# A change to a kernel

A Trainium2 kernel in Tile. Each change is traced through the code before it is run; then its result is given, and at the end why.

## The inputs

From the reference program:

~~~python
D_MODEL = 1024
BATCH = 1
SEQ = 256
DEPTH = 1
MEM_LEN = 256
MIX_WIDTH = 768
N_BRANCHES = 3
RNN_BLOCKS = 8
RNN_BLOCK = MIX_WIDTH // RNN_BLOCKS
RNN_CONV = 4
LRU_C = 8.0
GLA_HEADS = 4
GLA_DK = MIX_WIDTH // 2 // GLA_HEADS
GLA_DV = MIX_WIDTH // GLA_HEADS
GLA_LOW_RANK = 16
GLA_NORMALIZER = 16.0
GLA_CHUNK = 64
MEM_HEADS = 4
MEM_HEAD_DIM = MIX_WIDTH // MEM_HEADS
D_FF = 3 * D_MODEL
FFN_CONV = 3
EPS = 1e-6
IN_SPLITS = (MIX_WIDTH, GLA_HEADS * GLA_DK, GLA_HEADS * GLA_DK, GLA_HEADS * GLA_DV,
             GLA_HEADS * GLA_DV, GLA_LOW_RANK, MEM_HEADS * MEM_HEAD_DIM, N_BRANCHES * D_MODEL)
N_IN = sum(IN_SPLITS)
ATTN_HEADS = 6
ATTN_HEAD_DIM = 64
ATTN_WIDTH = ATTN_HEADS * ATTN_HEAD_DIM
MOBA_BLOCK = 256
MOBA_TOPK = 3
MOBA_QUERY_CHUNK = 64
SSD_HEADS = 6
SSD_HEAD_DIM = 64
SSD_WIDTH = SSD_HEADS * SSD_HEAD_DIM
SSD_GROUPS = 2
SSD_STATE = 128
SSD_CONV = 4
SSD_CHUNK = 128
XBC_WIDTH = SSD_WIDTH + 2 * SSD_GROUPS * SSD_STATE
POOL_WINDOWS = (2, 4, 8, 16)
def setup_inputs(seed=0):
    out = dict(first_inputs(seed))
    for name, value in second_inputs(seed + 1).items():
        if name != "x":
            out[name + "_2"] = value
    return out
def setup_inputs(seed=0):
    import zlib
    import numpy as np
    out = dict(_drawn_inputs(seed))
    spreads = {}
    factors = {'norm_mix': 2.878,
     'rg_b_a': 64.0,
     'rg_b_x': 64.0,
     'gla_b_decay': 8.0,
     'gla_norm': 6.715,
     'mem_norm': 8.0,
     'norm_ffn': 8.668,
     'ffn_conv_b': 26.43,
     'conv_b_2': 3.969,
     'rnn_conv_b': 8.0}
    for name, (base, spread) in spreads.items():
        noise = np.random.default_rng([zlib.crc32(name.encode()), seed]).standard_normal(out[name].shape)
        drawn = base * np.exp(spread * noise) if base else spread * noise
        out[name] = __import__('jax').numpy.asarray(drawn.astype(out[name].dtype))
    for name, factor in factors.items():
        out[name] = (out[name] * factor).astype(out[name].dtype)
    return out
~~~

## The kernel

This version passes the check below. Parts that the changes do not touch are left out, as marked.

~~~python
from contextlib import ExitStack
import numpy as np
import concourse.bass as bass
import concourse.tile as tile
from concourse import mybir
from concourse._compat import with_exitstack
F32 = mybir.dt.float32
F32R = mybir.dt.float32r
U32 = mybir.dt.uint32
I32 = mybir.dt.int32
AF = mybir.ActivationFunctionType
ALU = mybir.AluOpType
AX = mybir.AxisListType
P = 128
D = 1024
S = 256
KT = D // P
MIX = 768
MT = MIX // P
DK = 96
DV = 192
NH = 4
DFF = 3072
NF = DFF // P
FF2 = 2816
NF2 = FF2 // P
EPS = 1e-6
PAR_COLS = [
# ... lines 29 to 36 left out
POFF = {}
# ... lines 38 to 41 left out
NPAR = _o
CST_COLS = [("ident", 128), ("tri", 128), ("gmask", 128)]
COFF = {}
# ... lines 45 to 48 left out
NCST = _o
NCST2 = 128 + 512 + 256
RG_PAIRS = [(g * 3 + a, g * 3 + b) for g in range(2)
            for a, b in ((0, 0), (1, 0), (0, 1), (1, 1), (2, 1), (1, 2), (2, 2))]
BR_ORDER = (2, 0, 1)
IN2_ORDER = ("xbc3", "qk2_0", "xbc0", "qk2_1", "xbc1", "qk2_2", "vz0", "xbc2", "vz1", "pool", "vz2")
LAG = 3
def ffn_plan(up, dn, nf):
    plan = []
    for m in range(nf):
        plan.append((f"{up}{m}", KT, 256))
        if m % 2 == 1 and m // 2 >= LAG - 1:
            plan.append((f"{dn}{m // 2 - LAG + 1}", 2, 1024))
    return plan + [(f"{dn}{c}", 2, 1024) for c in range(nf // 2 - LAG + 1, nf // 2)]
# ... lines 63 to 85 left out
WOFF, WTOT = wplan()
# ... lines 87 to 89 left out
def build(ctx: ExitStack, tc: tile.TileContext, ins: dict, out: bass.AP, taps=None):
    nc = tc.nc
    act, dve, pool, pe = nc.scalar, nc.vector, nc.gpsimd, nc.tensor
    W = ins["w"]
    wrp = ctx.enter_context(tc.tile_pool(name="wrp", bufs=3))
    whp = ctx.enter_context(tc.tile_pool(name="whp", bufs=5))
    wlp = ctx.enter_context(tc.tile_pool(name="wlp", bufs=5))
    cp = ctx.enter_context(tc.tile_pool(name="cp", bufs=1))
    sp = ctx.enter_context(tc.tile_pool(name="sp", bufs=1))
    tp = ctx.enter_context(tc.tile_pool(name="tp", bufs=6))
    sm = ctx.enter_context(tc.tile_pool(name="sm", bufs=1))
    psp = ctx.enter_context(tc.tile_pool(name="psp", bufs=4, space=bass.MemoryType.PSUM))
    aup = ctx.enter_context(tc.tile_pool(name="aup", bufs=4, space=bass.MemoryType.PSUM))
    cnt = [0]
    def uid(p):
        cnt[0] += 1
        return f"{p}_{cnt[0]}"
    def t2(shape=None, dt=F32):
        return tp.tile(shape or [P, 512], dt, tag="t2", name=uid("t2"))
    def slot(tag, shape, dt=F32):
        return sp.tile(shape, dt, tag=tag, name=uid(tag))
    def small(shape):
        n = uid("sm")
        return sm.tile(shape, F32, tag=n, name=n)
    def bank(shape=None):
        return psp.tile(shape or [P, 2, 256], F32, tag="ps", name=uid("ps"))
    def aux(shape=None):
        return aup.tile(shape or [P, 2, 256], F32, tag="aux", name=uid("aux"))
    def tap(name, ap):
        if taps is not None and name in taps:
            nc.gpsimd.dma_start(taps[name], ap)
    def split(dst_h, dst_l, src, scale=None):
        if scale is None:
            act.activation(dst_h, src, AF.Copy)
            dve.tensor_tensor(dst_l, src, dst_h.bitcast(F32), op=ALU.subtract)
        else:
            act.activation(dst_h, src, AF.Identity, scale=scale)
            dve.scalar_tensor_tensor(dst_l, src, scale, dst_h.bitcast(F32),
                                     op0=ALU.mult, op1=ALU.subtract)
# ... lines 129 to 132 left out
    AHEAD = 3
    def emit_half(parts=1, between=None):
# ... lines 135 to 139 left out
        if i == 0:
            raws[name] = wrp.tile([P, 2048], F32, tag="raw", name=uid("raw"))
            if parts == 1:
                nc.sync.dma_start(raws[name][:, :n], src)
        raw = raws[name]
        wh = whp.tile([P, 1024], F32R, tag="wh", name=uid("wh"))
        wl = wlp.tile([P, 1024], F32R, tag="wl", name=uid("wl"))
# ... lines 147 to 157 left out
    def load_w(name, i):
        q = halves.index((name, i))
        while nxt[0] < min(q + AHEAD + 1, len(halves)):
            emit_half()
        return loaded.pop((name, i))
    def mm3(o, lh, ll, rh, rl, start, stop, skip=False):
        pe.matmul(o, lh, rh, start=start, stop=False, skip_group_check=skip)
        pe.matmul(o, lh, rl, start=False, stop=False, skip_group_check=skip)
        pe.matmul(o, ll, rh, start=False, stop=stop, skip_group_check=skip)
    def chunk_T(name, x, nk=KT, nm=2):
        ps = bank()
        for i in range(2):
            wh, wl = load_w(name, i)
            for m in range(nm):
                c = slice(m * P, (m + 1) * P)
                for k in range(nk // 2):
                    kk = i * (nk // 2) + k
                    mm3(ps[:, m, :], wh[:, k, c], wl[:, k, c], x[0][:, kk, :], x[1][:, kk, :],
                        kk == 0 and m == 0, kk == nk - 1, skip=True)
        return ps
    def chunk_tok(name, x, nk=KT):
        ps = bank()
        for i in range(2):
            wh, wl = load_w(name, i)
            for t in range(2):
                c = slice(t * P, (t + 1) * P)
                for k in range(nk // 2):
                    kk = i * (nk // 2) + k
                    mm3(ps[:, t, :], x[0][:, kk, c], x[1][:, kk, c], wh[:, k, :], wl[:, k, :],
                        kk == 0 and t == 0, kk == nk - 1, skip=True)
        return ps
    ones = cp.tile([P, P], F32, name="ones")
    dve.memset(ones, 1.0)
    par = cp.tile([P, NPAR], F32, name="par")
    nc.scalar.dma_start(par[:, :16], ins["par"][:, :16])
    warm = cp.tile([P, 1], F32, name="warm")
    act.activation(warm, ones[:, 0:1], AF.Identity)
    wps = aup.tile([P, P], F32, tag="aux", name="wps")
    for _ in range(12):
        pe.matmul(wps, ones, ones, start=True, stop=True)
    memr = slot("R1", [P, KT, S])
    xT = slot("R0", [P, KT, S])
    cst = cp.tile([P, NCST], F32, name="cst")
    def pv(name, i=0, n=1, rows=P):
        o, c = POFF[name]
        return par[:rows, o + i:o + i + n]
    def cv(name):
        o, c = COFF[name]
        return cst[:, o:o + c]
    ident, tri = cv("ident"), cv("tri")
    class Ssq:
        def __init__(self, scales=None):
            self.acc = None
            self.scales = scales
        def add(self, pair, src):
            sq = t2()
            if self.scales is None:
                act.activation(sq, src, AF.Square)
            else:
                for i in range(2):
                    act.activation(sq[:, i * 256:(i + 1) * 256], src[:, i * 256:(i + 1) * 256],
                                   AF.Square, scale=self.scales(2 * pair + i))
            if self.acc is None:
                self.acc = sq
            else:
                pool.tensor_tensor(self.acc, self.acc, sq, op=ALU.add)
            if pair == 3:
                pool.tensor_tensor(self.acc[:, :256], self.acc[:, :256], self.acc[:, 256:], op=ALU.add)
        def total(self):
            ps = aux([P, 2])
            for t in range(2):
                pe.matmul(ps[:, t:t + 1], self.acc[:, t * P:(t + 1) * P], ones[:, 0:1],
                          start=True, stop=True)
            return ps
    def wide(tag, rows=P):
        return sm.tile([rows, 256], F32, tag=tag, name=uid(tag))
    def mean_eps(src, n, dst=None):
        v = dst if dst is not None else small(src.shape)
        dve.tensor_scalar(v, src, 1.0 / n, EPS, op0=ALU.mult, op1=ALU.add)
        return v
    def rsqrt(v):
        y, h, t = small(v.shape), small(v.shape), small(v.shape)
        dve.tensor_scalar(y.bitcast(I32), v.bitcast(I32), -0.5, 1597463007.0, op0=ALU.mult, op1=ALU.add)
        dve.tensor_tensor(h, y, y, op=ALU.mult)
        dve.tensor_tensor(h, h, v, op=ALU.mult)
        dve.tensor_scalar(h, h, -0.5, 1.5, op0=ALU.mult, op1=ALU.add)
        dve.tensor_tensor(y, y, h, op=ALU.mult)
        dve.tensor_tensor(h, y, y, op=ALU.mult)
        dve.tensor_tensor(h, h, v, op=ALU.mult)
        dve.tensor_scalar(t, h, 0.375, -1.25, op0=ALU.mult, op1=ALU.add)
        dve.tensor_tensor(t, t, h, op=ALU.mult)
        dve.scalar_tensor_tensor(y, t, 1.875, y, op0=ALU.add, op1=ALU.mult)
        return y
    def widen(r, tag):
        ps = aux([P, 256])
        for t in range(2):
            pe.matmul(ps[:, t * P:(t + 1) * P], r[:, t:t + 1].to_broadcast([P, P]), ident,
                      start=True, stop=True)
        w = wide(tag)
        act.activation(w, ps, AF.Copy)
        return w
    def bc2(bc):
        return bc[:, None, :].to_broadcast([P, 2, 256])
    def flat(ap):
        return ap.rearrange("p a b -> p (a b)")
# ... lines 263 to 265 left out
    def mem_part(i):
        nc.sync.dma_start(memr[:, 2 * i:2 * i + 2, :], ins["memT"][:, 2 * i:2 * i + 2, :])
        for k in (2 * i, 2 * i + 1):
            split(mh[:, k, :], ml[:, k, :], memr[:, k, :], pv("g_mem", k))
    emit_half(2, mem_part)
    emit_half(2, mem_part)
    emit_half(2)
    emit_half(2)
    nc.sync.dma_start(cst, ins["cst"])
    emit_half()
    for i in range(2):
        nc.sync.dma_start(xT[:, 4 * i:4 * i + 4, :], ins["xT"][:, 4 * i:4 * i + 4, :])
    nc.sync.dma_start(par[:, 16:], ins["par"][:, 16:])
    c0 = chunk_T("memk0", m)
    sm_ = Ssq()
    for i in range(4):
        sm_.add(i, flat(memr[:, 2 * i:2 * i + 2, :]))
    c1 = chunk_T("memk1", m)
    rm_tok = rsqrt(mean_eps(sm_.total(), D))
    xh = slot("H0", [P, KT, S], F32R)
    xl = slot("H1", [P, KT, S], F32R)
    h = (xh, xl)
    sx = Ssq()
    for i in range(4):
        for k in (2 * i, 2 * i + 1):
            split(xh[:, k, :], xl[:, k, :], xT[:, k, :], pv("g_mix", k))
        sx.add(i, flat(xT[:, 2 * i:2 * i + 2, :]))
    c2 = chunk_T("memk2", m)
    rm = widen(rm_tok, "nA")
    lanes = [[], []]
    def step(n=1):
        for _ in range(n):
            for ln in lanes:
                while ln:
                    try:
                        next(ln[0])
                        break
                    except StopIteration:
                        ln.pop(0)
    def drain_bg():
        while any(lanes):
            step()
    mk = slot("M0", [P, MT, S])
    mv = slot("M2", [P, 2, MIX])
    mq = slot("M1", [P, MT, S])
    def evac_T(dst, ps, bc):
        dve.tensor_tensor(dst, ps, bc2(bc), op=ALU.mult)
    def evac_tok(dst, j, ps, rt, func=AF.Identity):
        for t in range(2):
            act.activation(dst[:, t, j * 256:(j + 1) * 256], ps[:, t, :], func, scale=rt[:, t:t + 1])
    for j, ps in enumerate((c0, c1, c2)):
# ... lines 317 to 326 left out
    def log1p_exp_neg_abs(dst, x, shape):
# ... lines 328 to 331 left out
        act.activation(e, e, AF.Exp, scale=-1.0)
# ... lines 333 to 337 left out
        for c in (15, 13, 11, 9, 7, 5, 3):
            dve.scalar_tensor_tensor(dst, dst, 1.0 / c, s2, op0=ALU.add, op1=ALU.mult)
        dve.scalar_tensor_tensor(dst, dst, 1.0, s, op0=ALU.add, op1=ALU.mult)
        dve.tensor_scalar(dst, dst, 2.0, None, op0=ALU.mult)
    log1p_exp_neg_abs(c8, lam, [P, 6])
    dve.scalar_tensor_tensor(c8, lam, 0.0, c8, op0=ALU.min, op1=ALU.subtract)
    dve.tensor_scalar(nc8, c8, -8.0, None, op0=ALU.mult)
    dve.tensor_scalar(c8, c8, 8.0, None, op0=ALU.mult)
    def pieces(hd):
        return (((0, 0, 128), (1, 0, 64)), ((1, 64, 128), (2, 0, 128)),
                ((3, 0, 128), (4, 0, 64)), ((4, 64, 128), (5, 0, 128)))[hd]
    outc = [None, None]
    def mem_attention():
        sc = DV ** -0.5
        prs = (slot("GQ", [P, 2, 2, 256]), slot("GK", [P, 2, 2, 256]))
        yield
        for hd in range(NH):
            pr = prs[hd // 2][:, hd % 2]
            ps = aux()
            for q in range(2):
                for i, (f, r0, r1) in enumerate(pieces(hd)):
                    pe.matmul(ps[:, q, :], mq[r0:r1, f, q * P:(q + 1) * P], mk[r0:r1, f, :],
                              start=i == 0, stop=i == 1)
            mx = small([P, 2])
            dve.tensor_reduce(mx, ps, axis=AX.X, op=ALU.max)
            dve.tensor_scalar(mx, mx, -sc, None, op0=ALU.mult)
            su = small([P, 2])
            for q in range(2):
                act.activation(pr[:, q, :], ps[:, q, :], AF.Exp, scale=sc, bias=mx[:, q:q + 1],
                               accum_out=su[:, q:q + 1])
            dve.reciprocal(su, su)
            for q in range(2):
                dve.tensor_scalar(pr[:, q, :], pr[:, q, :], su[:, q:q + 1], None, op0=ALU.mult)
            if hd % 2 == 1:
                yield
        yield
        och = slot("M0", [P, MT, S], F32R)
        ocl = slot("M1", [P, MT, S], F32R)
        outc[0], outc[1] = och, ocl
        pts = []
        for hd in range(NH):
            pr = prs[hd // 2][:, hd % 2]
            pt = aux()
            for mt in range(2):
                for q in range(2):
                    pe.transpose(pt[:, mt, q * P:(q + 1) * P], pr[:, q, mt * P:(mt + 1) * P], ident)
            pts.append(t2([P, 2, 256]))
            act.activation(pts[-1], pt, AF.Copy)
        yield
        pvb = None
        for hd in range(NH):
            d0 = 0
            for f, r0, r1 in pieces(hd):
                if r0 == 0 and f % 2 == 0:
                    pvb = aux()
                ps = pvb[:, f % 2, :]
                for mt in range(2):
                    pe.matmul(ps[r0:r1, :], mv[:, mt, hd * DV + d0:hd * DV + d0 + r1 - r0],
                              pts[hd][:, mt, :], start=mt == 0, stop=mt == 1)
                d0 += r1 - r0
                if r1 == P and f % 2 == 1:
                    split(och[:, f - 1:f + 1, :], ocl[:, f - 1:f + 1, :], pvb)
        yield
    for j in range(3):
        ps = chunk_T(f"mq{j}", h)
        evac_T(mq[:, 2 * j:2 * j + 2, :], ps, rx)
    tap("mk", mk)
    tap("mv", mv)
    tap("mq", mq)
    lanes[0].append(mem_attention())
    zr = slot("S0", [P, MT, S])
    xr = slot("S1", [P, MT, S])
    xrh = slot("S2", [P, MT, S], F32R)
    xrl = slot("S3", [P, MT, S], F32R)
    def conv_tile(dst, src, w, b, width):
        act.activation(dst, src, AF.Identity, scale=w(width - 1), bias=b)
        for s in range(1, width):
            dve.scalar_tensor_tensor(dst[:, s:], src[:, :S - s], w(width - 1 - s), dst[:, s:],
                                     op0=ALU.mult, op1=ALU.add)
    for j in range(3):
        ps = chunk_T(f"zrnn{j}", h)
        evac_T(zr[:, 2 * j:2 * j + 2, :], ps, rx)
        for f in (2 * j, 2 * j + 1):
            conv_tile(xr[:, f, :], zr[:, f, :], lambda i: pv("rnn_w", 6 * i + f), pv("rnn_b", f), 4)
            split(xrh[:, f, :], xrl[:, f, :], xr[:, f, :])
        step()
    tap("xr", xr)
    outa = [None, None]
    rgt = {}
    def rg_gate(name, bias, tag):
        r = slot(tag, [P, MT, S])
        for g in range(2):
            wh, wl = load_w(name, g)
            ps = None
            for mi in range(3):
                mm = 3 * g + mi
                if mm % 2 == 0 or mi == 0:
                    ps = bank()
                idx = [i for i, (k, m_) in enumerate(RG_PAIRS) if m_ == mm]
                for n, i in enumerate(idx):
                    k = RG_PAIRS[i][0]
                    mm3(ps[:, mm % 2, :], wh[:, i - 7 * g, :], wl[:, i - 7 * g, :], xrh[:, k, :],
                        xrl[:, k, :], n == 0, n == len(idx) - 1)
                act.activation(r[:, mm, :], ps[:, mm % 2, :], AF.Sigmoid, bias=pv(bias, mm))
        return r
    def rg_chain():
        r, ig = rgt["r"], rgt["i"]
        a = slot("S2", [P, MT, S])
        th = slot("S3", [P, MT, S])
        for f in range(MT):
            act.activation(a[:, f, :], r[:, f, :], AF.Exp, scale=c8[:, f:f + 1])
            act.activation(th[:, f, :], r[:, f, :], AF.Tanh, scale=nc8[:, f:f + 1])
        dve.tensor_tensor(flat(ig), flat(ig), flat(xr), op=ALU.mult)
        yield
        sq = slot("S4", [P, MT, S])
        act.activation(flat(sq), flat(a), AF.Square)
        dve.scalar_tensor_tensor(flat(th), flat(sq), 1.0, flat(th), op0=ALU.add, op1=ALU.mult)
        pool.memset(a[:, :, 0:1], 0.0)
        act.activation(flat(th), flat(th), AF.Sqrt)
        yield
        dve.tensor_tensor(flat(ig), flat(ig), flat(th), op=ALU.mult)
        hh = slot("S1", [P, MT, S])
        dve.tensor_tensor_scan(flat(hh), flat(a), flat(ig), 0.0, op0=ALU.mult, op1=ALU.add)
        yield
        tap("h", hh)
        oah = slot("S2", [P, MT, S], F32R)
        oal = slot("S4", [P, MT, S], F32R)
        outa[0], outa[1] = oah, oal
        split(flat(oah), flat(oal), flat(hh))
        yield
    gq = slot("GQ", [DK, NH, S])
    gk = slot("GK", [DK, NH, S])
    gst = {}
    def head_dma(dst, src, f0):
        pass
    for j in range(3):
        ps = chunk_T(f"qk{j}", h)
        st = t2([P, 2, 256])
        evac_T(st, ps, rx)
        for mi in range(2):
            ft = 2 * j + mi
            dst = gq if ft < 3 else gk
            r = (ft % 3) * P
            end = r + P
            src0 = 0
            while r < end:
                hd, p0 = divmod(r, DK)
                n = min(DK - p0, end - r)
                nc.gpsimd.dma_start(dst[p0:p0 + n, hd, :], st[src0:src0 + n, mi, :])
                r += n
                src0 += n
        step(1)
    rgt["r"] = rg_gate("rga", "rg_ba", "S4")
    step()
    rgt["i"] = rg_gate("rgx", "rg_bx", "S0")
    step()
    lanes[1].append(rg_chain())
    zd = wide("nD", 16)
    ps = chunk_T("dec", h, nm=1)
    dve.tensor_tensor(zd, ps[:16, 0, :], rx[:16], op=ALU.mult)
    gv = slot("V0", [P, 2, MIX])
    gg = slot("V1", [P, 2, MIX])
    gl = {}
    def gla_gates():
        gA = slot("H2", [DK, 2, 1024])
        gB = slot("H3", [DK, 2, 1024])
        gl["A"], gl["B"] = gA, gB
        d, e = gA[:, 0, :], gA[:, 1, :]
        mn, msk = gB[:, 0, :], gB[:, 1, :]
        pool.memset(msk, 1.0)
        pool.memset(msk.rearrange("p (c i) -> p c i", i=64)[:, :, 0:1], 0.0)
        gdw = slot("S5", [16, 384])
        nc.gpsimd.dma_start(gdw, ins["gdw"])
        for hp in range(2):
            ps = aux()
            for i in range(2):
                hd = 2 * hp + i
                pe.matmul(ps[:DK, i, :], gdw[:, hd * DK:(hd + 1) * DK], zd, start=True, stop=True)
                act.activation(d[:, hd * 256:(hd + 1) * 256], ps[:DK, i, :], AF.Identity,
                               bias=pv("gla_b", hd, rows=DK))
        act.activation(e, d, AF.Abs)
        act.activation(e, e, AF.Exp, scale=-1.0)
        act.activation(e, e, AF.Ln, bias=ones[:DK, 0:1])
        dve.scalar_tensor_tensor(mn, d, 0.0, e, op0=ALU.min, op1=ALU.subtract)
        yield
        G = d
        dve.tensor_tensor_scan(G, msk, mn, 0.0, op0=ALU.mult, op1=ALU.add)
        yield
        eg = e
        act.activation(eg, G, AF.Exp, scale=1.0 / 16)
        q2, k2 = flat(gq), flat(gk)
        dve.scalar_tensor_tensor(q2, eg, DK ** -0.5, q2, op0=ALU.mult, op1=ALU.mult)
        ke = mn
        act.activation(ke, G, AF.Exp, scale=-1.0 / 16)
        dve.tensor_tensor(ke, ke, k2, op=ALU.mult)
        yield
        G3 = G.rearrange("p (c i) -> p c i", i=64)
        glast = G3[:, :, 63:64]
        df = msk
        dve.tensor_tensor(df.rearrange("p (c i) -> p c i", i=64), glast.to_broadcast([DK, 16, 64]),
                          G3, op=ALU.subtract)
        act.activation(df, df, AF.Exp, scale=1.0 / 16)
        dec = small([DK, 16])
        act.activation(dec, G3[:, :, 63], AF.Exp, scale=1.0 / 16)
        dve.tensor_tensor(k2, k2, df, op=ALU.mult)
        gl["dec"] = dec
        gl["ke"] = ke.rearrange("p (h t) -> p h t", h=NH)
        yield
    def gla_scores():
        smt = slot("S3", [P, 2, NH, P])
        kt = slot("S1", [P, 2, NH * DK])
        gl["smt"], gl["kt"] = smt, kt
        ke = gl["ke"]
        pool.memset(smt, 0.0)
        gm = cv("gmask").bitcast(U32)[:, None, :].to_broadcast([P, NH, P])
        for t in range(2):
            ps = aux([P, NH, P])
            for hd in range(NH):
                pe.matmul(ps[:, hd, :], ke[:, hd, t * P:(t + 1) * P], gq[:, hd, t * P:(t + 1) * P],
                          start=True, stop=True)
            dve.copy_predicated(smt[:, t, :, :], gm, ps)
            rows = P if t == 0 else 64
            ps = aux([P, NH * DK])
            for hd in range(NH):
                pe.transpose(ps[:rows, hd * DK:(hd + 1) * DK], gk[:, hd, t * P:t * P + rows],
                             ident[:DK, :DK])
            act.activation(kt[:rows, t, :], ps[:rows, :], AF.Copy)
        yield
    def gla_state():
        kt, dec = gl["kt"], gl["dec"]
        sta = slot("S0", [DK, 2, MIX])
        stc = slot("S5", [DK, MIX])
        sts = [sta[:, 0, :], sta[:, 1, :], stc]
        gl["sts"] = sts
        for n in range(3):
            r = slice(64 * (n % 2), 64 * (n % 2) + 64)
            for hp in range(2):
                ps = aux([P, 2, DV])
                for i in range(2):
                    hd = 2 * hp + i
                    pe.matmul(ps[:DK, i, :], kt[r, n // 2, hd * DK:(hd + 1) * DK],
                              gv[r, n // 2, hd * DV:(hd + 1) * DV], start=True, stop=True)
                if n == 0:
                    act.activation(sts[0][:, hp * 384:(hp + 1) * 384],
                                   ps[:DK].rearrange("p a b -> p (a b)"), AF.Copy)
                else:
                    for i in range(2):
                        hd = 2 * hp + i
                        c = slice(hd * DV, (hd + 1) * DV)
                        dve.scalar_tensor_tensor(sts[n][:, c], sts[n - 1][:, c],
                                                 dec[:, hd * 4 + n:hd * 4 + n + 1],
                                                 ps[:DK, i, :], op0=ALU.mult, op1=ALU.add)
            yield
    outb = [None, None]
    def gla_out():
        smt, sts = gl["smt"], gl["sts"]
        ob = slot("M2", [P, 2, MIX])
        for t in range(2):
            ssq = small([P, NH])
            pss = []
            for hp in range(2):
                ps = aux([P, 2, DV])
                pss.append(ps)
                for i in range(2):
                    hd = 2 * hp + i
                    c = slice(hd * DV, (hd + 1) * DV)
                    pe.matmul(ps[:, i, :], smt[:, t, hd, :], gv[:, t, c], start=True, stop=False,
                              skip_group_check=True)
                    for n in (2 * t, 2 * t + 1):
                        if n == 0:
                            continue
                        r = slice(64 * (n % 2), 64 * (n % 2) + 64)
                        pe.matmul(ps[r, i, :], gq[:, hd, n * 64:(n + 1) * 64], sts[n - 1][:, c],
                                  start=False, stop=True, skip_group_check=True)
                for i in range(2):
                    hd = 2 * hp + i
                    jk = t2()
                    act.activation(jk[:, :DV], ps[:, i, :], AF.Square, accum_out=ssq[:, hd:hd + 1])
            rs = rsqrt(mean_eps(ssq, DV))
            for hd in range(NH):
                c = slice(hd * DV, (hd + 1) * DV)
                dve.scalar_tensor_tensor(ob[:, t, c], pss[hd // 2][:, hd % 2, :],
                                         rs[:, hd:hd + 1], gg[:, t, c],
                                         op0=ALU.mult, op1=ALU.mult)
            yield
        yield
        obh = slot("V0", [P, MT, S], F32R)
        obl = slot("S1", [P, MT, S], F32R)
        outb[0], outb[1] = obh, obl
        for j in range(3):
            ps = aux()
            for mi in range(2):
                for t in range(2):
                    pe.transpose(ps[:, mi, t * P:(t + 1) * P],
                                 ob[:, t, (2 * j + mi) * P:(2 * j + mi + 1) * P], ident)
            for mi in range(2):
                f = 2 * j + mi
                split(obh[:, f, :], obl[:, f, :], ps[:, mi, :], pv("gla_n", f))
        yield
    for j in range(3):
        evac_tok(gv, j, chunk_tok(f"v{j}", h), rx_tok)
        if j == 0:
            lanes[0].append(gla_gates())
        step()
    for j in range(3):
        evac_tok(gg, j, chunk_tok(f"g{j}", h), rx_tok, AF.Silu)
        step()
    lanes[0].append(gla_scores())
    lanes[0].append(gla_state())
    lanes[0].append(gla_out())
    merged = slot("R1", [P, KT, S])
    gh = None
    for bi, b in enumerate(BR_ORDER):
        if bi == 2:
            drain_bg()
            gh = slot("H2", [P, KT, S], F32R)
            glo = slot("H3", [P, KT, S], F32R)
        for j in range(4):
            ps = chunk_T(f"gate{b}_{j}", h)
            sg = t2([P, 2, 256])
            dve.tensor_tensor(sg, ps, bc2(rx), op=ALU.mult)
            act.activation(sg, sg, AF.Sigmoid)
            o = (outa, outb, outc)[b]
            ps = chunk_T(f"br{b}_{j}", o, nk=MT)
            dst = merged[:, 2 * j:2 * j + 2, :]
            if bi == 0:
                dve.tensor_tensor(dst, ps, sg, op=ALU.mult)
            else:
                dve.tensor_tensor(sg, ps, sg, op=ALU.mult)
                (dve if bi == 2 else pool).tensor_tensor(dst, dst, sg, op=ALU.add)
            if bi == 2:
                split(gh[:, 2 * j:2 * j + 2, :], glo[:, 2 * j:2 * j + 2, :], dst)
            else:
                step()
    tap("merged", merged)
    x1 = slot("R1", [P, KT, S])
    x1h = slot("H0", [P, KT, S], F32R)
    x1l = slot("H1", [P, KT, S], F32R)
    s1 = Ssq()
    def new_x(dst, ps, res, j, dh, dl, gain, ssqs):
        c = slice(2 * j, 2 * j + 2)
        dve.tensor_tensor(dst[:, c, :], ps, res[:, c, :], op=ALU.add)
        for k in (2 * j, 2 * j + 1):
            split(dh[:, k, :], dl[:, k, :], dst[:, k, :], gain(k))
        for s in ssqs:
            s.add(j, flat(dst[:, c, :]))
    for j in range(4):
        new_x(x1, chunk_T(f"wout{j}", (gh, glo)), xT, j, x1h, x1l, lambda k: pv("g_ffn", k), [s1])
    tap("x1", x1)
    def down_T(name, ph, accs, first, last):
        w = [load_w(name, 0)]
        if last:
            w.append(load_w(name, 1))
            od = [(m, k) for m in range(8) for k in range(2)]
        else:
            od = [(m, k) for k in range(2) for m in range(8)]
        for mo, k in od:
            if k == len(w):
                w.append(load_w(name, 1))
            wh, wl = w[k]
            c = slice(mo * P, (mo + 1) * P)
            mm3(accs[mo // 2][:, mo % 2, :], wh[:, 0, c], wl[:, 0, c], ph[0][:, k, :], ph[1][:, k, :],
                first and mo % 2 == 0 and k == 0, last and k == 1, skip=True)
    fin_g2 = small([P, 8])
    dve.tensor_tensor(fin_g2, pv("g_fin", 0, 8), pv("g_mix2", 0, 8), op=ALU.mult)
    def ffn(names, nf, x, ssq, rtag, body, down, mk_accs):
        pend, wait, st = [], [], {"accs": None, "hl": None, "r": None}
        def finish(m_, ps):
            if m_ % 2 == 0:
                st["hl"] = slot(f"S{(m_ // 2) % 4}", [P, 2, 2, 256], F32R)
            body(m_, ps, st["r"], st["hl"])
            if m_ % 2 == 1:
                pend.append((m_ // 2, st["hl"]))
        def run_down():
            c, t = pend.pop(0)
            if st["accs"] is None:
                st["accs"] = mk_accs()
            down(f"{names[1]}{c}", (t[:, 0], t[:, 1]), st["accs"], c == 0, c == nf // 2 - 1)
        rt = None
        for m_ in range(nf):
            wait.append((m_, chunk_T(f"{names[0]}{m_}", x)))
            if m_ == 0:
                continue
            if m_ == 1:
                rt = rsqrt(mean_eps(ssq.total(), D))
                continue
            if m_ == 2:
                st["r"] = widen(rt, rtag)
            while wait:
                finish(*wait.pop(0))
            if len(pend) == LAG:
                run_down()
        while pend:
            run_down()
        return st["accs"]
    def split_hl(hl, i, src):
        split(hl[:, 0, i, :], hl[:, 1, i, :], src)
    def ffn1_body(m_, ps, r, hl):
        u = t2([P, 2, 256])
        y = t2([P, 2, 256])
        dve.tensor_tensor(u, ps, bc2(r), op=ALU.mult)
        for i in range(2):
            f = m_ + NF * i
            conv_tile(y[:, i, :], u[:, i, :], lambda q: pv("ffn_w", 48 * q + f), pv("ffn_b", f), 3)
        act.activation(y[:, 0, :], y[:, 0, :], AF.Gelu_apprx_tanh)
        dve.tensor_tensor(y[:, 0, :], y[:, 0, :], y[:, 1, :], op=ALU.mult)
        split_hl(hl, m_ % 2, y[:, 0, :])
    accs = ffn(("up", "dn"), NF, (x1h, x1l), s1, "nA", ffn1_body, down_T,
               lambda: [aux() for _ in range(4)])
    x2 = slot("R0", [P, KT, S])
    x2h = slot("H2", [P, KT, S], F32R)
# ... lines 749 to 768 left out
    at = {}
    sd = {}
    def attention():
# ... lines 772 to 776 left out
        for hd in range(6):
# ... lines 778 to 791 left out
        for hd in range(6):
            act.activation(p0[:, hd, :], p0[:, hd, :], AF.Exp, bias=mx[:, hd:hd + 1],
                           accum_out=su[:, hd:hd + 1])
            act.activation(p1[:, hd, :], p1[:, hd, :], AF.Exp, bias=mx[:, 6 + hd:7 + hd],
                           accum_out=su[:, 6 + hd:7 + hd])
        dve.reciprocal(su, su)
        for hd in range(6):
            eng = pool if hd % 2 else dve
            eng.tensor_scalar(p0[:, hd, :], p0[:, hd, :], su[:, hd:hd + 1], None, op0=ALU.mult)
            eng.tensor_scalar(p1[:, hd, :], p1[:, hd, :], su[:, 6 + hd:7 + hd], None, op0=ALU.mult)
        yield
        yield
        pa = slot("M0", [P, 4, 384])
        pb = slot("R0", [P, 2, 384])
        pts = [pa[:, i, :] for i in range(4)] + [pb[:, i, :] for i in range(2)]
        for hd in range(6):
            pt = aux([P, 384])
            pe.transpose(pt[:, 0:128], p0[:, hd, :], ident)
            pe.transpose(pt[:, 128:256], p1[:, hd, 0:128], ident)
            pe.transpose(pt[:, 256:384], p1[:, hd, 128:256], ident)
            act.activation(pts[hd], pt, AF.Copy)
        yield
        v = at["v"]
        for hp in range(3):
            ps = aux([P, 256])
            for kt in range(2):
                for i in range(2):
                    hd = 2 * hp + i
                    r = slice(64 * i, 64 * i + 64)
                    c = slice(64 * hd, 64 * hd + 64)
                    if kt == 0:
                        pe.matmul(ps[r, :], v[:, 0, c], pts[hd][:, 0:256], start=True, stop=False,
                                  skip_group_check=True)
                    else:
                        pe.matmul(ps[r, 128:256], v[:, 1, c], pts[hd][:, 256:384], start=False,
                                  stop=True, skip_group_check=True)
            split(mxh[:, hp, :], mxl[:, hp, :], ps)
        yield
    def v6(ap):
        return ap.rearrange("p (a b) -> p a b", a=6)
    def bc6(ap):
        return ap.unsqueeze(2).to_broadcast([P, 6, 64])
    def ssd_dt():
        ps = aux([P, 2, 6])
        for t in range(2):
            pe.transpose(ps[:, t, :], dtT[:, t * P:(t + 1) * P], ident[:6, :6])
        x = small([P, 2, 6])
        dve.tensor_tensor(x, ps, pv("dtb", 0, 6)[:, None, :].to_broadcast([P, 2, 6]), op=ALU.add)
        log1p_exp_neg_abs(dt_tok, x, [P, 2, 6])
        dve.scalar_tensor_tensor(dt_tok, x, 0.0, dt_tok, op0=ALU.max, op1=ALU.add)
        a = small([P, 6])
        act.activation(a, pv("alog", 0, 6), AF.Exp)
        dta = small([P, 2, 6])
        dve.scalar_tensor_tensor(dta, dt_tok, -1.0, a[:, None, :].to_broadcast([P, 2, 6]),
                                 op0=ALU.mult, op1=ALU.mult)
        yield
        yield
        ps = aux([P, 2, 6])
        for t in range(2):
            pe.matmul(ps[:, t, :], tri, dta[:, t, :], start=True, stop=True)
        acum = small([P, 2, 6])
        dve.tensor_copy(acum, ps)
        L = slot("M2", [P, 2, 6, P])
        dtl = small([P, 6])
        for t in range(2):
            for hh in range(2):
                ps = aux([P, 3, P])
                for i in range(3):
                    hd = 3 * hh + i
                    pe.matmul(ps[:, i, :], dta[:, t, hd:hd + 1].to_broadcast([P, P]), tri,
                              start=True, stop=True)
                for i in range(3):
                    hd = 3 * hh + i
                    act.activation(L[:, t, hd, :], ps[:, i, :], AF.Relu, scale=-1.0,
                                   bias=acum[:, t, hd:hd + 1])
                if t == 0:
                    dve.tensor_tensor(dtl[:, 3 * hh:3 * hh + 3], ps[:, :, P - 1],
                                      acum[:, 0, 3 * hh:3 * hh + 3], op=ALU.subtract)
        lf = L.rearrange("p a b c -> p (a b c)")
        act.activation(lf, lf, AF.Exp, scale=-1.0)
        act.activation(dtl, dtl, AF.Exp)
        eac = small([P, 6])
        act.activation(eac, acum[:, 1, :], AF.Exp)
        sd["L"], sd["dte"], sd["eac"] = L, dtl, eac
        yield
    def ssd_main():
        L = sd["L"]
        xdt = slot("S5", [P, 2, 384])
        xsd = slot("S0", [P, 2, 384])
        gm = t2([P, 4, P])
        ps = aux([P, 4, P])
        for t in range(2):
            for g in range(2):
                c = slice(t * P, (t + 1) * P)
                pe.matmul(ps[:, 2 * t + g, :], bcc[:, g, c], bcc[:, 2 + g, c], start=True, stop=True)
        dve.tensor_tensor(gm, ps, tri[:, None, :].to_broadcast([P, 4, P]), op=ALU.mult)
        for t in range(2):
            ps = aux([P, 384])
            for f in range(3):
                pe.transpose(ps[:, f * P:(f + 1) * P], xsc[:, f, t * P:(t + 1) * P], ident)
            dve.tensor_tensor(v6(xdt[:, t, :]), v6(ps), bc6(dt_tok[:, t, :]), op=ALU.mult)
            dve.tensor_tensor(v6(xsd[:, t, :]), v6(ps), bc6(pv("dskip", 0, 6)), op=ALU.mult)
        ps = aux([P, 256])
        for g in range(2):
            pe.transpose(ps[:, g * P:(g + 1) * P], bcc[:, g, 0:P], ident)
        bt = t2()
        act.activation(bt[:, :256], ps, AF.Copy)
        for t in range(2):
            for g in range(2):
# ... lines 901 to 906 left out
        ps = aux([P, 2, DV])
# ... lines 908 to 920 left out
        ps = aux([P, 2, DV])
# ... lines 922 to 929 left out
        ssq = small([P, 4])
# ... lines 931 to 948 left out
    def xbc_conv(f):
        src = xs[:, f, :] if f < 3 else bcx[:, f - 3, :]
        dst = xsc[:, f, :] if f < 3 else bcc[:, f - 3, :]
        conv_tile(dst, src, lambda i: pv("cw2", 7 * i + f), pv("cb2", f), 4)
        act.activation(dst, dst, AF.Silu)
# ... lines 954 to 991 left out
    def pool_mix():
# ... lines 993 to 998 left out
        def dbl(dst, src, w):
            act.activation(dst[..., 0:w], src[..., 0:w], AF.Copy)
            dve.tensor_tensor(dst[..., w:], src[..., w:], src[..., :S - w], op=ALU.add)
# ... lines 1002 to 1005 left out
        for r, f, w_ in ((slice(0, 64), 0, s2[:, 0, :]), (slice(64, 128), 0, s4[:, 0, :]),
                         (slice(0, 64), 1, s8), (slice(64, 128), 1, s16)):
            dve.tensor_tensor(dv[r, f, :], w_[r], pcnt[r, f, :], op=ALU.mult)
        dve.tensor_tensor(dv, dv, pp, op=ALU.subtract)
    def pool_out():
        pw = c2[:, 640:896]
        for f in range(2):
            ps = aux([P, 256])
            pe.matmul(ps, pw[:, f * P:(f + 1) * P], at["dv"][:, f, :], start=True, stop=True)
            split(mxh[:, 3 + f, :], mxl[:, 3 + f, :], ps, pv("pscale", f))
    wait2 = []
    for i, name in enumerate(IN2_ORDER):
        ps = (chunk_tok if name.startswith("vz") else chunk_T)(name, h2)
        wait2.append((name, ps))
        if i == 1:
            v1 = mean_eps(sa.total(), D)
            v2 = small([P, 2])
            dve.tensor_scalar(v2, sb.total(), 1.0 / D, None, op0=ALU.mult)
            dve.scalar_tensor_tensor(v2, v1, EPS, v2, op0=ALU.mult, op1=ALU.add)
            e2_tok = rsqrt(v2)
        if i == 2:
            e2 = widen(e2_tok, "nC")
            r2_tok = rsqrt(v1)
        if i >= 2:
            while wait2:
                evac2(*wait2.pop(0), e2)
            if name == "vz2":
                pool_out()
            step()
        if name == "qk2_1":
            lanes[1].append(ssd_dt())
        elif name == "xbc1":
            lanes[0].append(attention())
        elif name == "xbc2":
            lanes[1].append(ssd_main())
        elif name == "qk2_2":
            r2 = widen(r2_tok, "nB")
        elif name == "vz0":
            for k in range(KT):
                dve.scalar_tensor_tensor(yT[:, k, :], x2[:, k, :], pv("g_fin", k), r2,
                                         op0=ALU.mult, op1=ALU.mult)
        elif name == "pool":
            pool_mix()
    tap("xsc", xsc)
    tap("bcc", bcc)
    tap("y", yT)
    x3 = slot("R0", [P, KT, S])
    x3h = slot("H2", [P, KT, S], F32R)
    x3l = slot("H3", [P, KT, S], F32R)
    accs = [bank() for _ in range(4)]
    for i in range(4):
        down_T(f"wo2_{i}", (mxh[:, 2 * i:2 * i + 2, :], mxl[:, 2 * i:2 * i + 2, :]), accs,
               i == 0, i == 3)
        if i > 0:
            step()
    drain_bg()
    s3 = Ssq()
    for j in range(4):
        new_x(x3, accs[j], yT, j, x3h, x3l, lambda k: pv("g_ffn2", k), [s3])
    tap("x3", x3)
    nfb = slot("GQ", [P, D])
    nc.gpsimd.dma_start(nfb, ins["nf"])
    def accs_tok():
        accs = [aux([P, 512]) for _ in range(4)]
        for t in range(2):
            for n in range(2):
                for i in range(4):
                    k = 4 * n + i
                    pe.matmul(accs[2 * t + n][:, i * P:(i + 1) * P], x3[:, k, t * P:(t + 1) * P], ident,
                              start=i == 0, stop=False, skip_group_check=True)
        return accs
    def down_tok(name, ph, accs, first, last):
        w = [load_w(name, 0)]
        if last:
            w.append(load_w(name, 1))
            od = [(t, n, k) for t in range(2) for n in range(2) for k in range(2)]
        else:
            od = [(t, n, k) for k in range(2) for t in range(2) for n in range(2)]
        for t, n, k in od:
            if k == len(w):
                w.append(load_w(name, 1))
            wh, wl = w[k]
            c = slice(t * P, (t + 1) * P)
            q = slice(n * 512, (n + 1) * 512)
            mm3(accs[2 * t + n], ph[0][:, k, c], ph[1][:, k, c], wh[:, 0, q], wl[:, 0, q],
                False, last and k == 1, skip=True)
    def ffn2_body(m_, ps, r, hl):
        u = t2([P, 2, 256])
        dve.tensor_tensor(u, ps, bc2(r), op=ALU.mult)
        act.activation(u[:, 0, :], u[:, 0, :], AF.Silu)
        dve.tensor_tensor(u[:, 0, :], u[:, 0, :], u[:, 1, :], op=ALU.mult)
        split_hl(hl, m_ % 2, u[:, 0, :])
    accs = ffn(("gu", "dn2_"), NF2, (x3h, x3l), s3, "nA", ffn2_body, down_tok, accs_tok)
    for t in range(2):
        ssq = small([P, 2])
        for n in range(2):
            jk = t2()
            act.activation(jk, accs[2 * t + n], AF.Square, accum_out=ssq[:, n:n + 1])
        r = small([P, 1])
        dve.tensor_tensor(r, ssq[:, 0:1], ssq[:, 1:2], op=ALU.add)
        r = rsqrt(mean_eps(r, D))
        for n in range(2):
            o = t2()
            dve.scalar_tensor_tensor(o, accs[2 * t + n], r, nfb[:, n * 512:(n + 1) * 512],
                                     op0=ALU.mult, op1=ALU.mult)
            nc.sync.dma_start(out[t * P:(t + 1) * P, n * 512:(n + 1) * 512], o)
def tcol(v):
    v = np.asarray(v, np.float32).reshape(-1)
    return np.ascontiguousarray(v.reshape(-1, P).T)
def tcols(w):
    w = np.asarray(w, np.float32)
    return np.concatenate([tcol(r) for r in w], axis=1)
def kchunks(w, n):
    w = np.asarray(w, np.float32)
    k = w.shape[0] // P
    w3 = w.reshape(k, P, -1).transpose(1, 0, 2)
    return [w3[:, :, j * n:(j + 1) * n] for j in range(w3.shape[2] // n)]
def pack(inp):
    g = {k: np.asarray(v) for k, v in inp.items()}
    for k in list(g):
        if k not in ("x", "mem", "final_norm", "norm_final_2"):
            g[k] = g[k][0]
    f32 = np.float32
    w_in = g["w_in"]
# ... lines 1130 to 1132 left out
    def put(name, arrs):
        for j, a in enumerate(arrs):
            ch[f"{name}{j}"] = a
# ... lines 1136 to 1206 left out
    def tT(a):
        return np.ascontiguousarray(np.asarray(a, f32)[0].reshape(S, KT, P).transpose(2, 1, 0))
# ... lines 1209 to 1214 left out
def kernel(**inputs):
    import concourse.bacc as bacc
    from concourse.bass_utils import run_bass_kernel_spmd
    arrays = pack(inputs)
    nc = bacc.Bacc("TRN2", target_bir_lowering=False, num_devices=1)
    ins = {k: nc.dram_tensor(k, v.shape, F32, kind="ExternalInput").ap() for k, v in arrays.items()}
    out = nc.dram_tensor("out_0_dram", (S, D), F32, kind="ExternalOutput").ap()
    with tile.TileContext(nc) as tc:
        build(tc, ins, out)
    r = run_bass_kernel_spmd(nc, [arrays], core_ids=[0])
    return r.results[0]["out_0_dram"].reshape(1, S, D)
~~~

## The check

Each version is built for the chip and then run in the instruction-level simulator with its race detector on. The run must end, and the outputs must be finite and agree with the reference within bounds. A version can fail by a data race, a semaphore race, a deadlock, NaN or inf, wrong values, a read of memory that it has not written, or a refusal by the build. The simulator fills memory that was never written with NaN and refuses most reads of bytes that still belong to an earlier tile. Tile gives a tile its slot at its first write; tiles of one tag take their slots in the order in which the code first writes them, while other ready work may be reordered; a deadlock over slots is found when the kernel is built.

## Change 1, to the kernel above

~~~diff
--- before.py
+++ after.py
@@ -239,9 +239,8 @@
         y, h, t = small(v.shape), small(v.shape), small(v.shape)
         dve.tensor_scalar(y.bitcast(I32), v.bitcast(I32), -0.5, 1597463007.0, op0=ALU.mult, op1=ALU.add)
         dve.tensor_tensor(h, y, y, op=ALU.mult)
-        dve.tensor_tensor(h, h, v, op=ALU.mult)
-        dve.tensor_scalar(h, h, -0.5, 1.5, op0=ALU.mult, op1=ALU.add)
-        dve.tensor_tensor(y, y, h, op=ALU.mult)
+        dve.scalar_tensor_tensor(h, h, -0.5, v, op0=ALU.mult, op1=ALU.mult)
+        dve.scalar_tensor_tensor(y, h, 1.5, y, op0=ALU.add, op1=ALU.mult)
         dve.tensor_tensor(h, y, y, op=ALU.mult)
         dve.tensor_tensor(h, h, v, op=ALU.mult)
         dve.tensor_scalar(t, h, 0.375, -1.25, op0=ALU.mult, op1=ALU.add)
@@ -384,19 +383,19 @@
             pts.append(t2([P, 2, 256]))
             act.activation(pts[-1], pt, AF.Copy)
         yield
-        pvb = None
-        for hd in range(NH):
-            d0 = 0
-            for f, r0, r1 in pieces(hd):
-                if r0 == 0 and f % 2 == 0:
-                    pvb = aux()
-                ps = pvb[:, f % 2, :]
+        for hp in range(2):
+            f0 = 3 * hp
+            h0, h1 = 2 * hp, 2 * hp + 1
+            for f, parts in ((f0, ((h0, 0, 0, 128),)),
+                             (f0 + 1, ((h0, 128, 0, 64), (h1, 0, 64, 128))),
+                             (f0 + 2, ((h1, 64, 0, 128),))):
+                ps = aux([P, 256])
                 for mt in range(2):
-                    pe.matmul(ps[r0:r1, :], mv[:, mt, hd * DV + d0:hd * DV + d0 + r1 - r0],
-                              pts[hd][:, mt, :], start=mt == 0, stop=mt == 1)
-                d0 += r1 - r0
-                if r1 == P and f % 2 == 1:
-                    split(och[:, f - 1:f + 1, :], ocl[:, f - 1:f + 1, :], pvb)
+                    for hd, d0, r0, r1 in parts:
+                        pe.matmul(ps[r0:r1, :], mv[:, mt, hd * DV + d0:hd * DV + d0 + r1 - r0],
+                                  pts[hd][:, mt, :], start=mt == 0, stop=mt == 1,
+                                  skip_group_check=True)
+                split(och[:, f, :], ocl[:, f, :], ps)
         yield
     for j in range(3):
         ps = chunk_T(f"mq{j}", h)
@@ -448,13 +447,11 @@
             act.activation(a[:, f, :], r[:, f, :], AF.Exp, scale=c8[:, f:f + 1])
             act.activation(th[:, f, :], r[:, f, :], AF.Tanh, scale=nc8[:, f:f + 1])
         dve.tensor_tensor(flat(ig), flat(ig), flat(xr), op=ALU.mult)
-        yield
         sq = slot("S4", [P, MT, S])
         act.activation(flat(sq), flat(a), AF.Square)
         dve.scalar_tensor_tensor(flat(th), flat(sq), 1.0, flat(th), op0=ALU.add, op1=ALU.mult)
         pool.memset(a[:, :, 0:1], 0.0)
         act.activation(flat(th), flat(th), AF.Sqrt)
-        yield
         dve.tensor_tensor(flat(ig), flat(ig), flat(th), op=ALU.mult)
         hh = slot("S1", [P, MT, S])
         dve.tensor_tensor_scan(flat(hh), flat(a), flat(ig), 0.0, op0=ALU.mult, op1=ALU.add)
@@ -491,7 +488,6 @@
     step()
     rgt["i"] = rg_gate("rgx", "rg_bx", "S0")
     step()
-    lanes[1].append(rg_chain())
     zd = wide("nD", 16)
     ps = chunk_T("dec", h, nm=1)
     dve.tensor_tensor(zd, ps[:16, 0, :], rx[:16], op=ALU.mult)
@@ -642,6 +638,7 @@
     for j in range(3):
         evac_tok(gg, j, chunk_tok(f"g{j}", h), rx_tok, AF.Silu)
         step()
+    lanes[1].append(rg_chain())
     lanes[0].append(gla_scores())
     lanes[0].append(gla_state())
     lanes[0].append(gla_out())
@@ -684,7 +681,7 @@
     for j in range(4):
         new_x(x1, chunk_T(f"wout{j}", (gh, glo)), xT, j, x1h, x1l, lambda k: pv("g_ffn", k), [s1])
     tap("x1", x1)
-    def down_T(name, ph, accs, first, last):
+    def down_T(name, ph, accs, first, last, mid=None):
         w = [load_w(name, 0)]
         if last:
             w.append(load_w(name, 1))
@@ -693,6 +690,8 @@
             od = [(m, k) for k in range(2) for m in range(8)]
         for mo, k in od:
             if k == len(w):
+                if mid is not None:
+                    mid()
                 w.append(load_w(name, 1))
             wh, wl = w[k]
             c = slice(mo * P, (mo + 1) * P)
@@ -844,6 +843,7 @@
         dta = small([P, 2, 6])
         dve.scalar_tensor_tensor(dta, dt_tok, -1.0, a[:, None, :].to_broadcast([P, 2, 6]),
                                  op0=ALU.mult, op1=ALU.mult)
+        yield
         yield
         yield
         ps = aux([P, 2, 6])
@@ -1055,10 +1055,7 @@
     accs = [bank() for _ in range(4)]
     for i in range(4):
         down_T(f"wo2_{i}", (mxh[:, 2 * i:2 * i + 2, :], mxl[:, 2 * i:2 * i + 2, :]), accs,
-               i == 0, i == 3)
-        if i > 0:
-            step()
-    drain_bg()
+               i == 0, i == 3, step if i == 2 else None)
     s3 = Ssq()
     for j in range(4):
         new_x(x3, accs[j], yT, j, x3h, x3l, lambda k: pv("g_ffn2", k), [s3])
@@ -1098,17 +1095,28 @@
     accs = ffn(("gu", "dn2_"), NF2, (x3h, x3l), s3, "nA", ffn2_body, down_tok, accs_tok)
     for t in range(2):
         ssq = small([P, 2])
+        o = [t2(), t2()]
         for n in range(2):
+            nf = nfb[:, n * 512:(n + 1) * 512]
             jk = t2()
             act.activation(jk, accs[2 * t + n], AF.Square, accum_out=ssq[:, n:n + 1])
-        r = small([P, 1])
-        dve.tensor_tensor(r, ssq[:, 0:1], ssq[:, 1:2], op=ALU.add)
-        r = rsqrt(mean_eps(r, D))
-        for n in range(2):
-            o = t2()
-            dve.scalar_tensor_tensor(o, accs[2 * t + n], r, nfb[:, n * 512:(n + 1) * 512],
+            if n == 0:
+                dve.tensor_tensor(o[0], accs[2 * t], nf, op=ALU.mult)
+        v, r, q = small([P, 1]), small([P, 1]), small([P, 1])
+        dve.tensor_scalar(v, ssq[:, 0:1], 1.0 / D, EPS, op0=ALU.mult, op1=ALU.add)
+        dve.scalar_tensor_tensor(v, ssq[:, 1:2], 1.0 / D, v, op0=ALU.mult, op1=ALU.add)
+        act.activation(r, v, AF.Sqrt)
+        dve.reciprocal(r, r)
+        dve.tensor_tensor(q, r, r, op=ALU.mult)
+        dve.scalar_tensor_tensor(q, q, -0.5, v, op0=ALU.mult, op1=ALU.mult)
+        dve.scalar_tensor_tensor(r, q, 1.5, r, op0=ALU.add, op1=ALU.mult)
+        act.activation(o[0], o[0], AF.Copy, scale=r)
+        nc.scalar.dma_start(out[t * P:(t + 1) * P, 0:512], o[0])
+        for i in range(2):
+            c = slice(256 * i, 256 * i + 256)
+            dve.scalar_tensor_tensor(o[1][:, c], accs[2 * t + 1][:, c], r, nfb[:, 512 + 256 * i:768 + 256 * i],
                                      op0=ALU.mult, op1=ALU.mult)
-            nc.sync.dma_start(out[t * P:(t + 1) * P, n * 512:(n + 1) * 512], o)
+            nc.sync.dma_start(out[t * P:(t + 1) * P, 512 + 256 * i:768 + 256 * i], o[1][:, c])
 def tcol(v):
     v = np.asarray(v, np.float32).reshape(-1)
     return np.ascontiguousarray(v.reshape(-1, P).T)
~~~

### Trace

1. Hunks in order.
- `rsqrt`: three DVE ops become two, on the same `small` tiles.
- `mem_attention` PV part: `pvb` pairs become one `aux([P, 256])` per feature tile f, six tiles of tag `aux` (PSUM, 4 bufs).
- `rg_chain`: two `yield`s go, so `a` (S2), `th` (S3), `sq` (S4) and `hh` (S1) are all written in one segment.
- `lanes[1].append(rg_chain())` moves from before `dec` to after the `gg` loop.
- `down_T` gains `mid`, called before the second half is loaded.
- `ssd_dt`: one more `yield`.
- `wo2` loop: steps after i=1,2,3 and `drain_bg()` go; one `step` comes as `mid` at i=2.
- Final norm: new scaling order, tiles `o[0]`, `o[1]`, `jk` of tag `t2` (6 bufs), Sqrt, and DMAs on the scalar and sync queues.

2. `rsqrt`: the old form gave h = y²·v, then -0.5h+1.5, then y·h. The new one gives h = (y²·-0.5)·v, then y = (h+1.5)·y. This is the same algebra, with SBUF fp32 operands and a legal form already used in the last line of the function. Closed.

3. PV part. `pieces(0)` gives f0 rows 0-128 and f1 rows 0-64; `pieces(1)` gives f1 rows 64-128 and f2 rows 0-128. The new table for hp=0 has f0 with h0 d0=0, f1 with h0 d0=128 and h1 d0=0, and f2 with h1 d0=64. For hp=1, f0=3 repeats this with heads 2 and 3. The columns match the old `d0`. Do the two open groups in f1 clear each other? They write partitions 0-63 and 64-127, which are different quadrants, and the Trainium skill (PSUM page) states that groups in different quadrants of one bank are independent. Closed.

4. The moved append. Which generator reaches each tag first? Lane state by hand:
- `mem_attention` has six yields. The `zrnn` steps take 1-3, the `qk` steps take 4-6, and the step after `rga` exhausts it.
- `gla_gates` is appended at v0 and has four yields: v0, v1, v2, g0. The step at g1 exhausts it, and g2 does nothing.
- Then lane 1 gets `rg_chain`, and lane 0 gets `gla_scores`, `gla_state`, `gla_out`.

The first step after that is at bi=0, j=0. `step` iterates `for ln in lanes`, so lane 0 is traced first, then lane 1.

5. Code order in that step. `gla_scores` writes `smt = slot("S3", ...)` through `pool.memset(smt, 0.0)`, then `kt = slot("S1", ...)` through `act.activation(kt[:rows, t, :], ...)`. After that, `rg_chain` writes `a` (S2), `th` (S3), `sq` (S4) and `hh` (S1). Before the change `rg_chain` was entered at v0, so `th` and `hh` preceded `smt` and `kt`. Now the order in tag S3 is `smt`, `th`, and in tag S1 it is `xr`, `kt`, `hh`. `sp` has `bufs=1`.

6. Does `kt` itself block at once? It needs `xr` released. The last read of `xr` is `dve.tensor_tensor(flat(ig), flat(ig), flat(xr), op=ALU.mult)`, traced later but dependent only on the gates. Ready work may be reordered, so that multiply can go ahead and `kt` gets its slot. No cycle from this pair alone, and no stale read either.

7. Does `hh` ever get S1? It needs `kt` released, hence all `kt` reads done: the matmuls of `gla_state` for n=0, 1, 2. The second step (j=1) traces `gla_state` n=0 and writes `sta = slot("S0", [DK, 2, MIX])` through `act.activation(sts[0][...], ps...)`. S0 was last held by `ig` (`rg_gate("rgx", "rg_bx", "S0")`). `ig` is released only after its last reader, `dve.tensor_tensor_scan(flat(hh), flat(a), flat(ig), ...)`. That scan is the first write of `hh`.

8. Can the `kt` reads finish without `sta`, by being hoisted? The `gla_state` matmuls each fill an `aux` tile: two per n, six in all, against 4 bufs. The n=0 pair is evacuated only into `sts[0]`, which is `sta`. The n=1 pair is evacuated into `sts[1]`, also `sta`, reading `sts[0]`. With `sta` lacking a slot, four `aux` tiles stay held, and the n=2 matmuls, which read `kt[0:64, 1, :]`, have no bank. So `kt` cannot be released. The chain closes: scan → `hh` in S1 → `kt` released → n=2 matmuls → an `aux` slot → evacuation into `sta` → S0 → `ig` released → scan.

9. A second ring agrees. `th` in S3 waits for `smt`, whose last readers are the `gla_out` matmuls. Those need `aux` tiles that come after the blocked ones, while `ig*th`, which precedes the scan, waits for `th`. Both rings are independent of timing, because first writes within a tag follow code order.

10. Could merging the two yields matter alone? It only puts `th` and `hh` in the same segment. The inversion comes from lane 0 going first. `outa` itself would be set by the second step, before branch 0 reads it at bi=1, so no Python error on `None` comes before the scheduling.

11. `down_T` with `mid`: at i=2 the branch `k == len(w)` is met once, at k=1, so one step. i=3 is `last` and takes no `mid`. Whether the lanes are exhausted by then rests on `attention` and `ssd_main`, both partly left out. The rows `mxh[:, 3:5]` come from `pool_out`. This stays undecided and is not needed.

12. `ssd_dt`: appended after i=3, with four yields now at i=4 to 7. `ssd_main` is appended after the step of i=7 and starts at i=8, when `sd["L"]` is set. In order.

13. Final norm. v = ssq0/D+EPS+ssq1/D, r = 1/sqrt(v), then one Newton step r(1.5-0.5·v·r²), which is correct. Four `t2` tiles per t against 6 bufs, and each is released by its DMA or activation. `o[1]` is first written after both `jk` tiles; nothing among them waits for a later one. The slices 512+256i to 768+256i cover the second half. Each DVE op has at most one PSUM tensor input. Closed.

14. Weighing: the S1/S0/`aux` ring of steps 7 and 8 is certain on every schedule and is met while slots are assigned at build, before any simulation. The only open item, step 11, would come later. The forecast is a deadlock over slots, found by the build.

Verdict before the run: it deadlocks (chance of passing: 4 in 100).

### Result

The version deadlocked.

~~~text
DeadlockException: Deadlock detected!
Tile S3_266_2055 (needed by I-2057, InstActivation from kernel.py::448) is waiting for a slot of tag 'S3' of pool 'sp' (bufs=1); all of that tag's slots are held by S3_259_2027.
Tile S4_267_2069 (needed by I-2070, InstActivation from kernel.py::451) is waiting for a slot of tag 'S4' of pool 'sp' (bufs=1); all of that tag's slots are held by S4_174_1355.
Tile S0_282_2187 (needed by I-2192, InstActivation from kernel.py::577) is waiting for a slot of tag 'S0' of pool 'sp' (bufs=1); all of that tag's slots are held by S0_184_1418.
Tile aux_316_2431 (needed by I-2432, InstMatmult from kernel.py::574) is waiting for a slot of tag 'aux' of pool 'aup' (bufs=4); all of that tag's slots are held by aux_284_2189, aux_285_2193, aux_301_2311, aux_302_2316.
Tile wh_344_2591 (needed by I-2593, InstActivation from kernel.py::123) is waiting for a slot of tag 'wh' of pool 'whp' (bufs=5); all of that tag's slots are held by wh_314_2408, wh_319_2442, wh_322_2472, wh_326_2504, wh_329_2528.
Tile raw_370_2771 (needed by I-2772, InstDMACopy from kernel.py::143) is waiting for a slot of tag 'raw' of pool 'wrp' (bufs=3); all of that tag's slots are held by raw_328_2526, raw_346_2619, raw_353_2675.
If the tiles on a line above must be live at the same time, raise bufs= for their tag or give some of them another tag.
  line 1230, in kernel: with tile.TileContext(nc) as tc:
~~~

## Trying a fix

Steps 8 and 9 found it. S3_266 is `th` behind `smt` (S3_259); S4_267 is `sq` behind `r` (S4_174); S0_282 is `sta` behind `ig` (S0_184). aux_284, 285, 301 and 302 are the n=0 and n=1 pairs, and aux_316 is n=2.

~~~diff
--- before.py
+++ after.py
@@ -639,5 +639,5 @@
         evac_tok(gg, j, chunk_tok(f"g{j}", h), rx_tok, AF.Silu)
         step()
-    lanes[1].append(rg_chain())
+    lanes[0].append(rg_chain())
     lanes[0].append(gla_scores())
     lanes[0].append(gla_state())
~~~

In lane 0 `rg_chain` runs whole before `gla_scores`, so `th` precedes `smt`, `hh` precedes `kt`, and `ig` frees S0 before `sta`. `outa` is set at the second step, before branch 0. The GLA tail slips two steps and `drain_bg` ends it before branch 1. The remaining risk is step 11: the left-out yields of `ssd_main` must fit four steps. The old step after wo2_1 suggests that they do. Chance of passing: 87 in 100.

The patched version passed the check.

The pass confirms that the slot order closes and that the wo2 schedule holds; the patched version was not run on a chip. The patch cures the fault and keeps the late append. It gives up the interleaving of `rg_chain` with the GLA generators: the last `gla_out` part moves into `drain_bg`. Giving the GLA generators lane 1 instead would keep their steps, but was not run. The forecast on `ssd_main` rested on left-out lines.

## Why change 1 failed

The deciding rule follows from the check's terms: tiles of one tag are first written in code order, and with `bufs=1` the earlier one must be released before the later one gets the slot. Reordering ready work cannot change that. Before the change, the append ahead of `dec` let `rg_chain` finish within the `v` and `gg` steps, before `gla_scores` was in any lane.

On a chip. The build stops while the instructions are being ordered, so no program exists and nothing reaches a chip.

The trace in hindsight. The deciding steps are 4, 5, 8 and 9. The message reports the S3 ring of step 9 and has no line for S1, so the S1 ring that steps 7, 8 and 14 put first follows from the code but is not reported. Both rings share the S0 and `aux` links, and the patch removes both. The patched version passed with the new `rsqrt`, PV tiles, extra `yield`, `mid` step and final norm unchanged. That settles the doubt of step 11 for this check and agrees with steps 2, 3, 12 and 13, though no hunk was tested alone.

To carry over. When a generator that writes pool tiles is moved to another append or another lane, list for each tag the new order of first writes across lanes. Then count the tiles of each tag that are live at once against its `bufs`, and follow whether the release that a waiting tile needs depends on that tile, directly or through other tags.
